# A change to a kernel

A Trainium2 kernel in raw Bass. Each change is traced through the code before it is run; then its result is given, and at the end why.

## The inputs

From the reference program:

~~~python
D_MODEL = 1024
BATCH = 1
SEQ = 512
DEPTH = 2
N_MIXERS = 2
N_A_LAYERS = (DEPTH + 1) // 2
N_B_LAYERS = DEPTH // 2
RMS_EPS = 1e-6
LRU_WIDTH = D_MODEL
LRU_HEADS = 4
LRU_BLOCK = LRU_WIDTH // LRU_HEADS
CONV_WIDTH = 4
LRU_C = 8.0
RWKV_HEAD = 64
RWKV_HEADS = D_MODEL // RWKV_HEAD
DECAY_LORA = 64
AAA_LORA = 64
GATE_LORA = 128
RWKV_GN_EPS = 64e-5
MEM_LEN = 256
MEM_HEADS = 4
MEM_HEAD_DIM = D_MODEL // MEM_HEADS
D_FF = 4 * D_MODEL
DEPTH_2 = 1
N_MEM = 256
EPS = 1e-6
HEAD_DIM = 64
DIL_PATTERNS = ((128, 1), (512, 4), (2048, 16))
N_GROUPS = len(DIL_PATTERNS)
ATTN_SLOTS = 4
ATTN_HEADS = N_GROUPS * ATTN_SLOTS
ATTN_WIDTH = ATTN_HEADS * HEAD_DIM
ATTN_OUT = ATTN_SLOTS * HEAD_DIM
ROT_DIM = HEAD_DIM // 4
ROPE_THETA = 500000.0
CONV_WIDTH_2 = 768
CONV_K = 3
MEM_HEAD_DIM_2 = 128
MEM_WIDTH = MEM_HEADS * MEM_HEAD_DIM_2
N_BRANCH = 3
IN_COLS = sum(IN_SIZES)
IN_SPLITS = tuple(int(c) for c in np.cumsum(IN_SIZES)[:-1])
N_EXPERT_GROUPS = 4
EXPERTS_PER_GROUP = 8
def setup_inputs(seed=0):
    out = dict(first_inputs(seed))
    for name, value in second_inputs(seed + 1).items():
        if name != "x":
            out[name + "_2"] = value
    return out
def setup_inputs(seed=0):
    import zlib
    import numpy as np
    out = dict(_drawn_inputs(seed))
    spreads = {}
    factors = {'a_gate_b': 7.372,
     'b_w1': 8.0,
     'b_w2': 8.0,
     'b_gn_b': 8.0,
     'g_mem_2': 8.0,
     'g_qn_attn_2': 8.0,
     'g_kn_attn_2': 8.0,
     'g_qn_mem_2': 8.0,
     'g_kn_mem_2': 8.0,
     'b_router_group_2': 33.897,
     'b_router_expert_2': 42.78,
     'g_ffn_2': 5.077}
    for name, (base, spread) in spreads.items():
        noise = np.random.default_rng([zlib.crc32(name.encode()), seed]).standard_normal(out[name].shape)
        drawn = base * np.exp(spread * noise) if base else spread * noise
        out[name] = __import__('jax').numpy.asarray(drawn.astype(out[name].dtype))
    for name, factor in factors.items():
        out[name] = (out[name] * factor).astype(out[name].dtype)
    return out
~~~

## The kernel

This version passes the check below. Parts that the changes do not touch are left out, as marked.

~~~python
from contextlib import ExitStack
import numpy as np
import concourse.bass as bass
from concourse import mybir
F32 = mybir.dt.float32
I32 = mybir.dt.int32
F32R = mybir.dt.float32r
U32 = mybir.dt.uint32
ALU = mybir.AluOpType
ACT = mybir.ActivationFunctionType
AX_X = mybir.AxisListType.X
P = 128
D = 1024
T = 512
DT = D // P
TT = T // P
# ... lines 17 to 26 left out
DECAY = float(np.exp(np.float32(-0.5)))
# ... lines 28 to 30 left out
EF = 512
CAP = 64
# ... lines 33 to 39 stand in the diff
    cols, at = {}, 0
    for name, n in [
# ... lines 42 to 49 left out
PCOL, NPAR = param_columns()
def const_columns():
    cols, width = {}, {}
    for region, name, n in [
        ("all", "ident", 128), ("all", "ones", 128), ("all", "blk", 128),
        ("B", "reset", 512), ("B", "gmask", 512),
# ... lines 56 to 62 stand in the diff
    return cols, width
CCOL, CWIDTH = const_columns()
def constants():
    c = {r: np.zeros((P, w), np.float32) for r, w in CWIDTH.items()}
    def put(name, a):
        region, at, n = CCOL[name]
        c[region][:, at:at + n] = a
    i = np.arange(P)
    put("ident", np.eye(P))
    put("ones", 1.0)
    put("blk", (i[:, None] // HD == i[None] // HD))
    put("reset", (np.arange(T) % CH != 0)[None].repeat(P, 0))
# ... lines 75 to 85 left out
    inv = np.float32(500000.0) ** (-np.arange(0, 16, 2, dtype=np.float32) / np.float32(16))
    put("inv", np.where(d < 16, inv[d % 8], 0.0)[:, None])
    put("ropeon", (d < 16)[:, None])
    put("ropeoff", (d >= 16)[:, None])
    put("tri", i[:, None] < i[None])
    same_class = i[None] - i[:, None]
    put("m1", np.concatenate([np.where(np.abs(4 * same_class + c) <= 64, 0.0, -BIG)
                              for c in range(-3, 4)], 1))
    put("m23", np.concatenate([np.where(np.abs(same_class) <= 64, 0.0, -BIG),
                               np.where(same_class % 4 == 0, 0.0, -BIG)], 1))
    put("tie", (64.0 - np.arange(32))[None].repeat(P, 0))
    put("extra", np.arange(NX)[None].repeat(P, 0))
    put("first", (CAP * np.arange(32))[None].repeat(P, 0))
# ... lines 99 to 104 stand in the diff
                 after=None, split=False):
        self.split = split
        self.name, self.src, self.cols, self.kind, self.evac = name, src, cols, kind, evac
# ... lines 108 to 112 left out
        self.after = after
# ... lines 114 to 123 left out
SHARED = {
# ... lines 125 to 143 left out
                        "sine_ready"],
    "heads_products": ["key_summed", "head_summed", "rotated", "scale_spread"],
# ... lines 146 to 160 stand in the diff
def program(nc, a, out, phases, known):
    ctx = ExitStack()
    with ctx:
# ... lines 164 to 170 left out
        def mark(name, key, by=1):
            s = sem(name)
            given[GROUP.get(name, name)] += by
            assert (name, key) not in marked, (name, key)
            marked[name, key] = given[GROUP.get(name, name)]
            return s, by
        def at(name, key):
            if known is None:
                return sem(name), 1
            v = known[name, key]
            return at(*v) if isinstance(v, tuple) else (sem(name), v)
        def sb(name, shape, dt=F32):
            return ctx.enter_context(nc.sbuf_tensor(name, shape, dt))
# ... lines 184 to 189 left out
        X = sb("X", [P, DT, T])
# ... lines 191 to 200 left out
        SC, SCP = both("SC", [P, 6, T])
        SQ = SC[:, 0:2, :]
        TMP = SC[:, 2:4, :]
        RS = SC[:, 4, :]
        LW = SC[:, 5, :]
        LB = sb("LB", [P, 2, T])
        comp = sb("comp", [P, 56])
        Pc = sb("Pc", [P, 8, T // CH])
        small = sb("small", [P, 256])
        eps_sb = sb("eps_sb", [P, 8])
        BK = ctx.enter_context(nc.psum_tensor("product_banks", [P, 4, T], F32))
        banks = [BK[:, i, :] for i in range(4)]
# ... lines 213 to 221 stand in the diff
        flat = Wr.rearrange("p r n -> p (r n)")
        def tile(n, k=None):
            return A[:, n, :] if k is None else A[:, n:n + k, :]
        def pc(name, j=0, n=1):
            first, _ = PCOL[name]
            return par[:, first + j:first + j + n]
        def cc(name, a0=0, n=None):
            r, first, m = CCOL[name]
            return con[r][:, first + a0:first + a0 + (m if n is None else n)]
# ... lines 231 to 247 left out
        def memory_plan(i, tag, after=None):
# ... lines 249 to 309 left out
        for tag in ("a0", "a1_"):
            if tag + "q" in by_name:
                q0 = tile0[tag + "q"]
                late, first = tiles[q0 + 7], tiles[q0 + 8:q0 + 10]
# ... lines 314 to 357 left out
        for name, free in (("w_o", ("rb_kept", (TT - 1, 7))), ("cx", ("masked", (NU_ - 1, 1)))):
            if name in split0:
                first = next(s for s in range(split0[name], len(split_uses)) if parts_slot[s] == 2)
# ... lines 361 to 372 left out
        def weights_high(act, upto):
            for s in range(highs[0], min(upto + 1, len(split_uses))):
                g = split_from[s][0]
                act.wait_ge(*at(f"weights_in_slot{g % RING}", g))
# ... lines 377 to 408 left out
        def load_weights(sp, names=None):
            g = 0
            for L in plan:
                for n, c in enumerate(L.chunks):
                    if g >= RING:
                        sp.wait_ge(*at(*chunk_uses[g - RING]))
                    if L.after:
                        sp.wait_ge(*at(*L.after))
# ... lines 417 to 419 left out
                    sp.dma_start(dst, src).then_inc(*mark(f"weights_in_slot{g % RING}", g, 16))
# ... lines 421 to 429 left out
        def slot_of(pe, name, n, kk, ww):
            g = chunk0[name] + n
            pe.wait_ge(*at(f"weights_in_slot{g % RING}", g))
# ... lines 433 to 526 left out
        def await_product(eng, name, t):
            eng.wait_ge(*at("products_done", (name, t)))
# ... lines 529 to 574 left out
        def norm_sum(pe, n, first=0, last=DT - 1, width=T):
# ... lines 576 to 676 left out
        def link(dve, ins):
            chain[0] += 1
            ins.then_inc(sem("vector_step"), 1)
            dve.wait_ge(sem("vector_step"), chain[0])
# ... lines 681 to 691 left out
        def lru_act(act):
# ... lines 693 to 725 left out
            for j in range(8):
# ... lines 727 to 732 left out
                nc.scalar.activation(tile(24 + j), tile(24 + j), ACT.Exp,
                                     scale=small[:, 16 + j:17 + j]).then_inc(
# ... lines 735 to 746 left out
            for j in range(8):
                ps = take_product(act, "w_out", j, ahead=(j < 7))
                branch_square(act, "l0o", j, ps[:, :], bias=pc("b_out", j))
                nc.scalar.activation(tile(24 + j), ps[:, :], ACT.Identity, scale=gain(0, 1)(j),
                                     bias=small[:, 24 + j:25 + j]).then_inc(
# ... lines 752 to 842 left out
        def value_rows(tag, m, c0, n):
            first = 12 if tag == "c" else 52
# ... lines 845 to 899 left out
        def softmax_act(act, tag, h, scale):
# ... lines 901 to 903 left out
            for q in range(TT):
                nc.scalar.activation(probs(h)[:, q, :], scores[:, q, :], ACT.Exp,
                                     bias=small[:, 32 + 4 * (h % 2) + q:33 + 4 * (h % 2) + q],
                                     scale=scale,
                                     accum_out=small[:, 40 + 4 * (h % 2) + q:41 + 4 * (h % 2) + q]).then_inc(
# ... lines 909 to 979 left out
        def softmax_max_dve(dve, tag, h, scale):
            m0 = 32 + 4 * (h % 2)
# ... lines 982 to 1103 left out
        def own_max_dve(dve, h):
            m0 = 32 + 4 * (h % 2)
# ... lines 1106 to 1110 left out
        def own_exp_act(act, h):
# ... lines 1112 to 1114 left out
            for q in range(TT):
                nc.scalar.activation(probs(h)[:, q, :], scores[:, q, :], ACT.Exp,
                                     bias=small[:, 32 + 4 * (h % 2) + q:33 + 4 * (h % 2) + q],
                                     scale=query_scale(h, q),
                                     accum_out=small[:, 40 + 4 * (h % 2) + q:41 + 4 * (h % 2) + q]).then_inc(
# ... lines 1120 to 1198 left out
        def rope_pe(pe, n):
# ... lines 1200 to 1208 left out
            pe.matmul((B6, B7)[n % 2][:, :], cc("rot"), tile(i), start=True, stop=True).then_inc(
# ... lines 1210 to 1285 left out
        def dil_mask_dve(dve, i):
# ... lines 1287 to 1291 left out
            for g, (a0, w, mask) in enumerate(((0, T, cc("m1", (3 - n) * P, T)),
                                               (T, 2 * P, cc("m23")))):
                nc.vector.tensor_tensor_reduce(
                    out=unit_scores(i)[:, a0:a0 + w], in0=score_banks(i)[:, a0:a0 + w], in1=mask,
                    scale=1.0, scalar=-3e38, op0=ALU.add, op1=ALU.max,
                    accum_out=small[:, c0 + g:c0 + g + 1]).then_inc(*mark("masked", (i, g)))
# ... lines 1298 to 1314 left out
        def dil_exp_act(act, i):
            c0 = 64 + 8 * (i % 3)
            act.wait_ge(*at("dil_max_ready", i))
            nc.scalar.activation(unit_scores(i), unit_scores(i), ACT.Exp,
                                 bias=small[:, c0 + 4:c0 + 5], scale=0.125,
                                 accum_out=small[:, c0 + 5:c0 + 6]).then_inc(
# ... lines 1321 to 1428 left out
        def second_dve(dve):
            if "B" not in phases:
                memory_norm(dve, "c")
            nc.vector.memset(small[:, 254:255], 0.0).then_inc(*mark("residual_free", 0))
# ... lines 1433 to 1476 left out
            for b in range(3):
                for j in range(8):
                    dve.wait_ge(*at("products_read_by_act", (f"gate{b}", j)))
# ... lines 1480 to 1500 left out
        lbf = LB.rearrange("p a t -> p (a t)")
        tmf = TMP.rearrange("p a t -> p (a t)")
# ... lines 1503 to 1522 left out
        HR = flat[:, 0:4096].rearrange("p (m n) -> p m n", m=TT)
        XR = H.rearrange("p a t -> p (a t)")[:, 0:4096].rearrange("p (m n) -> p m n", m=TT)
        XS = [flat[:, 4096 + 1024 * s:5120 + 1024 * s] for s in range(2)]
# ... lines 1526 to 1528 left out
        YR = [flat[:, 2048 + 1024 * s:3072 + 1024 * s] for s in range(2)]
        def onehot_dve(dve, shifted, n, dst):
            v = TIEV[:, :, 0:n]
            link(dve, nc.vector.tensor_scalar(v, shifted, 0.0, None, ALU.is_equal))
            link(dve, nc.vector.tensor_tensor(
                v, v, cc("tie", 0, n)[:, None, :].broadcast_to([P, 4, n]), ALU.mult))
            link(dve, nc.vector.tensor_reduce(TIEM, v, AX_X, ALU.max))
            link(dve, nc.vector.tensor_tensor(dst, v, TIEM[:, :, None].broadcast_to([P, 4, n]),
                                              ALU.is_equal))
# ... lines 1538 to 1544 stand in the diff
        def gained_act(act, t):
            act.wait_ge(*at("products_read_by_dve", ("wout2", t)))
            nc.scalar.activation(hn(t), X[:, t, :], ACT.Copy, scale=pc("g_ffn", t)).then_inc(
                *mark("gained_ready", t))
            if 3 <= t < DT - 1:
                act.wait_ge(*at("squares_added", ("h2", t - 2)))
            nc.scalar.activation(square_of_row(t), X[:, t, :], ACT.Square).then_inc(
                *mark("squares_ready", ("h2", t)))
        def row_squares_dve(dve, t):
            dve.wait_ge(*at("squares_ready", ("h2", t)))
            if t > 1:
                dve.wait_ge(*at("squares_added", ("h2", t - 1)))
            nc.vector.tensor_tensor(LW, square_of_row(t), LW, ALU.add).then_inc(
                *mark("squares_added", ("h2", t)))
# ... lines 1559 to 1571 left out
        def route_dve(dve):
# ... lines 1573 to 1615 left out
            link(dve, nc.vector.tensor_reduce(NB, TMPB.rearrange("p c n -> p n c"), AX_X, ALU.add))
            link(dve, nc.vector.tensor_tensor_scan(BEND, ones[:, 0:32], NB, 0.0, ALU.mult, ALU.add))
            link(dve, nc.vector.tensor_tensor(BST, BEND, NB, ALU.subtract))
            link(dve, nc.vector.tensor_tensor(JUMP, BST, cc("beyond"), ALU.add))
            ranks = S2[:, 1, 0:128].rearrange("p (m n) -> p m n", m=4)
            link(dve, nc.vector.tensor_scalar(OVER, ranks, float(CAP), float(CAP), ALU.is_ge,
                                              ALU.mult))
            link(dve, nc.vector.tensor_tensor(
                OVER, OVER, JUMP[:, None, :].broadcast_to([P, 4, 32]), ALU.mult))
            link(dve, nc.vector.tensor_tensor(
                DEST, ranks, cc("first")[:, None, :].broadcast_to([P, 4, 32]), ALU.add))
            link(dve, nc.vector.tensor_tensor(DEST, DEST, OVER, ALU.add))
# ... lines 1628 to 1635 stand in the diff
            link(dve, ins)
            for m in range(TT):
                ins = nc.vector.scalar_tensor_tensor(
                    out=FIRST[:, m, :], in0=cc("place"), scalar=DSUMS[1][:, m:m + 1],
                    in1=FIRST[:, m, :], op0=ALU.is_equal, op1=ALU.add)
            ins.then_inc(*mark("first_places_ready", 0))
            link(dve, nc.vector.tensor_tensor(
                CMP, BEND[:, None, :].broadcast_to([P, NX, NE]),
                cc("extra")[:, :, None].broadcast_to([P, NX, NE]), ALU.is_le))
            link(dve, nc.vector.tensor_reduce(BF_, CMP, AX_X, ALU.add))
            link(dve, nc.vector.tensor_scalar(BF_, BF_, float(P), cc("row"), ALU.mult, ALU.add))
            nc.vector.tensor_copy(wrow[:, 0:NX], BF_).then_inc(*mark("extras_known", 0))
            dve.wait_ge(*at("margin_exp_ready", 0))
            link(dve, nc.vector.tensor_reduce(SMG, EXG, AX_X, ALU.add))
            link(dve, nc.vector.tensor_scalar(wts[:, 0:4], EX, 1.0, None, ALU.add))
# ... lines 1651 to 1656 stand in the diff
                                 bias=eps_col(EPS)).then_inc(*mark("row_root_ready", 0))
            def rows(key, dst, **kw):
                for m in range(TT):
                    for g in range(2):
                        act.wait_ge(*at("turned", (key, m, g)))
                        nc.scalar.activation(dst[:, m, g * 512:(g + 1) * 512],
                                             (B6, B7)[g][:, :], ACT.Copy,
                                             **{n: v(m) for n, v in kw.items()}).then_inc(
                            *mark("rows_ready", (key, m, g)))
            act.wait_ge(*at("row_scale_ready", 0))
            rows("h2", HR, scale=lambda m: RSC[:, m:m + 1])
# ... lines 1668 to 1681 left out
        def route_pe(pe):
            pe.wait_ge(*at("squares_added", ("h2", DT - 2)))
            row_sums_pe(pe, LW, False)
            router_pe(pe, DT - 1)
            pe.wait_ge(*at("squares_ready", ("h2", DT - 1)))
# ... lines 1687 to 1689 left out
            for m in range(TT):
                for k in range(m + 1):
                    pe.matmul(S2[:, 1, 32 * m:32 * m + 32], ones if k < m else cc("tri"),
# ... lines 1693 to 1696 left out
            turn_rows_pe(pe, xt, "xr", lambda m, g: [("rows_ready", ("xr", m - 1, g) if m else
                                                      ("h2", 3, g))])
        def first_rows_pe(pe):
            pe.wait_ge(*at("first_places_ready", 0))
            pe.wait_ge(*at("rows_ready", ("xr", TT - 1, 1)))
            for k in range(8):
                for m in range(TT):
                    mm = pe.matmul((B6, B7)[k // 4][:, (k % 4) * P:(k % 4 + 1) * P],
# ... lines 1705 to 1727 stand in the diff
        STAGES = [("gate", 0), ("up", 0)]
        for b in range(1, len(PAIRS)):
            STAGES += [("gate", b), ("up", b), ("down", b - 1)]
        STAGES += [("down", len(PAIRS) - 1)]
        LOADS = [(kind, b, h) for kind, b in STAGES for h in range(halves(b))]
        LOAD_AT = {key: g for g, key in enumerate(LOADS)}
        def unit_slot(key):
            place = (2, 3, 4, 5, 6, 0, 1, 7)[LOAD_AT[key] % RINGW]
            return X[:, :, :] if place == 7 else A[:, 8 * place:8 * place + 8, :]
        def unit_rows(key):
            v = unit_slot(key)
            return v.rearrange("p (k a) t -> p k (a t)", k=4) if key[0] == "down" else v
        def unit_ready(pe, key):
            who = "extra" if PAIRS[key[1]][0] == "extra" else "unit"
            pe.wait_ge(*at(f"{who}_loaded{LOAD_AT[key] % RINGW}", key))
# ... lines 1743 to 1746 left out
        def slot_free(eng, key):
            g = LOAD_AT[key]
            if g >= RINGW:
                kind, b, _ = LOADS[g - RINGW]
                eng.wait_ge(*at("unit_used", (kind, b)))
            elif "C" in phases:
                eng.wait_ge(*at(*SLOT_FREE[g]))
        EXPERT_W = {"gate": a.w_gate_2[0], "up": a.w_up_2[0], "down": a.w_down_2[0]}
        def load_main(sp, key):
            kind, b, h = key
            slot_free(sp, key)
            e = 2 * PAIRS[b][1] + h
            src = EXPERT_W[kind][e].rearrange("(p k) n -> p k n", p=P)
            sp.dma_start(unit_rows(key), src).then_inc(
                *mark(f"unit_loaded{LOAD_AT[key] % RINGW}", key, 16))
        def load_extra(pool, key):
            kind, b, h = key
            slot_free(pool, key)
            x = 2 * PAIRS[b][1] + h
            src = EXPERT_W[kind].rearrange("e (p k) n -> (e p) (k n)", p=P)
            pool.indirect_dma_start(
                out=unit_slot(key).rearrange("p k t -> p (k t)"), out_offset=None, in_=src,
# ... lines 1769 to 1793 stand in the diff
            for g in range(2):
                for i in range(4):
                    mm = pe.transpose((B6, B7)[g][:, i * P:(i + 1) * P],
                                      XS[b % 2][:, 4 * g + i:D:DT], ident)
            mm.then_inc(*mark("pair_rows_turned", b))
        def pair_product_pe(pe, kind, b):
            for h in range(halves(b)):
                unit_ready(pe, (kind, b, h))
            for k in range(8):
                for h in range(halves(b)):
                    r = slice(CAP * h, CAP * h + CAP)
                    mm = pe.matmul(BK[r, 0 if kind == "gate" else 1, :],
                                   XT[b % 2][:, k * P + CAP * h:k * P + CAP * h + CAP],
                                   unit_rows((kind, b, h))[:, k, :], start=(k == 0),
                                   stop=(k == 7))
            mm.then_inc(*mark("unit_used", (kind, b)))
        def pair_gate_pe(pe, b):
# ... lines 1811 to 1813 left out
            else:
                pe.wait_ge(*at("rows_known", 0))
# ... lines 1816 to 1827 left out
        def pair_down_pe(pe, b):
# ... lines 1829 to 1831 left out
            if b:
                pe.wait_ge(*at("pair_output_ready", (b - 1, 1)))
# ... lines 1834 to 1841 left out
            mm.then_inc(*mark("unit_used", ("down", b)))
        def experts_pe(pe):
            last = len(PAIRS) - 1
            first_rows_pe(pe)
            for b in range(len(PAIRS)):
# ... lines 1847 to 1849 left out
                if b < last:
# ... lines 1851 to 1854 left out
            hidden_turn_pe(pe, last)
            pair_down_pe(pe, last)
        def pair_rows_act(act, b):
            act.wait_ge(*at("pair_rows_turned", b))
            if b >= 2:
                act.wait_ge(*at("unit_used", ("up", b - 2)))
# ... lines 1861 to 1874 stand in the diff
            act.wait_ge(*at("hidden_turned", b))
            if b >= 2:
                act.wait_ge(*at("unit_used", ("down", b - 2)))
            nc.scalar.activation(HT[b % 2], S2[:, 0, :], ACT.Copy).then_inc(
                *mark("hidden_turned_ready", b))
        def pair_out_act(act, b):
            act.wait_ge(*at("unit_used", ("down", b)))
            if b >= 2:
                act.wait_ge(*at(f"pair_stored{b % 2}", b - 2))
# ... lines 1884 to 1892 stand in the diff
            for b in range(len(PAIRS)):
                pair_silu_act(act, b)
                if b:
                    hidden_turn_act(act, b - 1)
                if b < last:
# ... lines 1898 to 1900 left out
            hidden_turn_act(act, last)
            pair_out_act(act, last)
        def experts_dve(dve):
            for b in range(len(PAIRS)):
                dve.wait_ge(*at("silu_ready", b))
                dve.wait_ge(*at("unit_used", ("up", b)))
                nc.vector.tensor_tensor(HROW[b % 2], BK[:, 1, :], HROW[b % 2], ALU.mult).then_inc(
# ... lines 1908 to 1929 stand in the diff
                        in1=XR[:, m, :], op0=ALU.mult, op1=ALU.add)
                    if k == 0:
                        link(dve, ins)
                    else:
                        ins.then_inc(*mark("token_done", m))
        def store_sp(sp):
            for m in range(TT):
                sp.wait_ge(*at("token_done", m))
                sp.dma_start(out[m * P:(m + 1) * P, :], XR[:, m, :]).then_inc(
                    *mark(f"output_stored{m}", 0, 16))
            for m in range(TT):
                sp.wait_ge(*at(f"output_stored{m}", 0))
        def memory_ahead(tag):
            return tag == "m1" and "C" in phases
        def mlp_act(act, i, tag, prev):
            early_parts_act(act, tag + "n", gain(i, 4), x_ready(prev), arena(40))
            for h in range(2):
                up = f"{tag}up{h}"
                def rectified(j):
                    z = tile(40 + j % 4)
                    act.wait_ge(*at("products_read_by_dve", (up, j)))
                    alink(act, nc.scalar.activation(z, z, ACT.Square))
                    high_part(act, (up, j), high(j), z, [])
                for j in range(16):
                    take_product(act, up, j)
                    if h == 0 and j == SIDE - 1:
                        norm_root(act, tag + "n")
                        for t in range(SIDE - 1):
# ... lines 1958 to 1965 stand in the diff
                    norm_root(act, "cm", width=M)
                if h == 0:
# ... lines 1968 to 1991 left out
        def mlp_dve(dve, i, tag):
            norm_rstd(dve, tag + "n")
            for h in range(2):
                up, down = f"{tag}up{h}", f"{tag}down{h}"
                for j in range(17):
                    if j < 16:
                        ps = await_product(dve, up, j)
# ... lines 1999 to 2046 left out
        def mix_act(act, m):
            i, name = MIX[m]
            for t in range(8):
# ... lines 2050 to 2052 left out
                    act.wait_ge(*at("products_done", LASTMM[MIX[m - 2][1]]))
                nc.scalar.activation(mixbuf(m, t), hn(t), ACT.Copy,
                                     scale=comp[:, i * 8 + t:i * 8 + t + 1]).then_inc(
# ... lines 2056 to 2070 stand in the diff
                kw = {} if bias is None else {"bias": pc(bias, j)}
                nc.scalar.activation(dst(j), ps[0:rows, :], func, **kw).then_inc(
                    *mark("products_read_by_act", (name, j)))
        def rwkv_act(act, prev):
# ... lines 2075 to 2081 stand in the diff
            mix_act(act, 2)
            take(act, "w1", lambda j: LW[0:64, :], ACT.Tanh, n=1, rows=64)
# ... lines 2084 to 2088 left out
            take(act, "a1", lambda j: LB[0:64, 0, :], ACT.Copy, n=1, rows=64)
            mix_act(act, 5)
            take(act, "a2", arena(32), ACT.Sigmoid, "a0")
            take(act, "g1", lambda j: LB[:, 1, :], ACT.Sigmoid, n=1)
# ... lines 2093 to 2111 left out
            for j in range(8):
# ... lines 2113 to 2123 left out
                nc.scalar.activation(Pc[:, j, :], tile(40 + j)[:, CH - 1:T:CH], ACT.Copy).then_inc(
# ... lines 2125 to 2408 left out
        def chunk_dve(dve, tl, c):
# ... lines 2410 to 2419 left out
            for g in range(2):
# ... lines 2421 to 2426 left out
                nc.vector.tensor_tensor(new, new, Pc[:, 4 * g:4 * g + 4, n:n + 1]
                                        .broadcast_to([P, 4, HD]), ALU.mult).then_inc(
# ... lines 2429 to 2440 left out
        def rwkv_pe(pe):
# ... lines 2442 to 2448 left out
            for m, (i, name) in enumerate(MIX):
# ... lines 2450 to 2453 left out
                first = {"r": "r", "w": "w1", "k": "k_", "a": "a1", "v": "v_", "g": "g1"}[name]
# ... lines 2455 to 2472 left out
            for tl in range(TT):
                rows_pe(pe, tl)
                pe.wait_ge(*at("rows_ready", (tl, 2, 1)))
# ... lines 2476 to 2487 left out
        def rows_pe(pe, tl):
            for n, src in enumerate((AT_, BT_, KT_)):
                for g in range(2):
                    if n:
                        pe.wait_ge(*at("rows_ready", (tl, n - 1, g)))
                    elif tl == 0:
                        pe.wait_ge(*at("rows_ready", ("v", TT - 1, g)))
# ... lines 2495 to 2498 left out
        def turn_pe(pe, src, ready, _, key):
            for m in range(TT):
                for g in range(2):
                    for r in ready(g):
                        pe.wait_ge(*at(*r))
                    if m:
                        pe.wait_ge(*at("rows_ready", (key, m - 1, g)))
# ... lines 2506 to 2509 left out
        def rwkv_dve(dve):
# ... lines 2511 to 2514 left out
            nc.vector.memset(small[:, 255:256], 0.0).then_inc(*mark("complements_ready", 0))
# ... lines 2516 to 2685 left out
        def _(sp):
            for i in range(4):
                sp.dma_start(X[:, 2 * i:2 * i + 2, :], a.xT[:, 2 * i:2 * i + 2, :]).then_inc(
                    *mark(f"loaded_x{i}", 0, 16))
# ... lines 2690 to 2695 stand in the diff
            pool.dma_start(par[:, :], a.par).then_inc(*mark("loaded_par", 0, 16))
            pool.dma_start(con["all"][:, :], a.conall).then_inc(*mark("loaded_conall", 0, 16))
# ... lines 2698 to 2725 left out
            if "C" in phases:
# ... lines 2727 to 2733 left out
                pool.dma_start(tile(20).bitcast(I32), pos).then_inc(
# ... lines 2735 to 2739 left out
                pool.dma_start(BR[:, 0:4], a.b_router_group_2.broadcast_to([P, 4])).then_inc(
                    *mark("loaded_router_bias", 0, 16))
                pool.dma_start(BR[:, 4:36], a.b_router_expert_2.broadcast_to([P, 32])).then_inc(
                    *mark("loaded_router_bias2", 0, 16))
                for n in ("cq", "qa", "ka", "cx", "cc", "cb", "gate0", "gate1", "gate2", "wout2"):
                    split_weights(pool, n)
            if "D" in phases:
                third_uses = [s for s in range(len(split_uses)) if parts_slot[s] == 2]
# ... lines 2748 to 2761 stand in the diff
                lru_act(act)
                attend_act(act, 0, "a0", "l0o", 1.0 / 16, 4, 2, None, None, None)
                mlp_act(act, 0, "m0", "a0x")
# ... lines 2765 to 2773 left out
            if phases[-1] == "C":
                act.wait_ge(*at("products_read_by_dve", ("wout2", 7)))
                act.dma_start(out, X[:, :, :]).then_inc(*mark("output_stored", 0, 16))
                act.wait_ge(*at("output_stored", 0))
            elif phases[-1] != "D":
                act.wait_ge(*at("residual_ready", ({"A": "m0x", "B": "m1x"}[phases[-1]], 7)))
                act.dma_start(out, X[:, :, :]).then_inc(*mark("output_stored", 0, 16))
                act.wait_ge(*at("output_stored", 0))
# ... lines 2782 to 2798 left out
        def _(dve):
            if "D" in phases:
                nc.vector.memset(LB[:, :, :], 0.0).then_inc(*mark("zeros_set", 0))
# ... lines 2802 to 2849 left out
def kernel(**inputs):
# ... lines 2851 to 2854 left out
    def build(known):
        nc = bacc.Bacc("TRN2", target_bir_lowering=False, num_devices=1)
        a = SimpleNamespace(**{n: nc.dram_tensor(f"in_{n}", v.shape, mybir.dt.from_np(v.dtype),
                                                 kind="ExternalInput").ap()
# ... lines 2859 to 2865 left out
    got = r.results[0]["out_dram"]
# ... lines 2867 to 2869 left out
~~~

## The check

Each version is built for the chip and then run in the instruction-level simulator with its race detector on. The run must end, and the outputs must be finite and agree with the reference within bounds. A version can fail by a data race, a semaphore race, a deadlock, NaN or inf, wrong values, a read of memory that it has not written, or a refusal by the build. The simulator fills memory that was never written with NaN and refuses most reads of bytes that still belong to an earlier tile.

## Change 1, to the kernel above

~~~diff
--- before.py
+++ after.py
@@ -33,7 +33,8 @@
 NX = 2 * T // (CAP + 1)
 NPAIR = NE // 2
 XPAIR = (NX + 1) // 2
-NROW = (NPAIR + XPAIR) * P
+NCOL = NPAIR + XPAIR
+NO_ROW = 65536.0
 UNIT = 8 * T
 RINGW = 8
 def param_columns():
@@ -56,7 +57,7 @@
         ("C", "rot", 128), ("C", "inv", 1), ("C", "ropeon", 1), ("C", "ropeoff", 1),
         ("C", "m1", 896), ("C", "m23", 256),
         ("D", "tri", 128), ("D", "tie", 32), ("D", "extra", NX), ("D", "first", 32),
-        ("D", "beyond", 32), ("D", "row", 1), ("D", "place", 128),
+        ("D", "beyond", 32), ("D", "row", 1), ("D", "place", 128), ("D", "token", 8),
     ]:
         cols[name] = (region, width.get(region, 0), n)
         width[region] = width.get(region, 0) + n
@@ -99,6 +100,7 @@
     put("beyond", (NE - 1.0 - np.arange(32))[None].repeat(P, 0))
     put("row", i[:, None])
     put("place", i[None].repeat(P, 0))
+    put("token", i[:, None] + P * np.arange(8)[None] - NO_ROW)
     return c
 class Lin:
     def __init__(self, name, src, cols, k=D, kind="chan", evac="act", w=None, rows=TT,
@@ -146,15 +148,16 @@
     "branches_by_act": ["branch_scaled", "projected"],
     "routing_by_vector": ["row_scale_ready", "group_shifted", "margin_ready", "choices_ready",
                           "extras_known", "rows_known", "first_places_ready", "hidden_ready",
-                          "token_done"],
+                          "row_ids_ready", "token_done"],
     "routing_by_scalar": ["gained_ready", "row_root_ready", "group_exp_ready", "margin_exp_ready"],
     "routing_sums": ["router_done", "row_squares_summed"],
     "routing_products": ["ranks_done"],
     "experts_by_scalar": ["pair_rows_ready", "silu_ready", "hidden_turned_ready",
                           "pair_output_ready"],
     "experts_products": ["pair_rows_turned", "hidden_turned"],
-    **{f"tokens_moved{j}": [f"scattered{j}", f"gathered{j}"] for j in range(8)},
-    **{f"sync_moved{j}": [f"weights_in_slot{j}", f"output_stored{j}"] for j in range(TT)},
+    **{f"sync_moved{j}": [f"weights_in_slot{j}", f"h2_stored{j}", f"outputs_loaded{j}",
+                          f"output_stored{j}"]
+       for j in range(TT)},
     "parts_by_vector": ["part_source_ready", "low_part_ready"],
 }
 GROUP = {kind: group for group, kinds in SHARED.items() for kind in kinds}
@@ -213,9 +216,13 @@
         wts = sb("wts", [P, 8])
         rows_of = sb("rows_of", [P, 8], I32)
         wrow = sb("wrow", [P, 16], I32)
+        row_ids = sb("row_ids", [P, NCOL])
+        from_row = sb("from_row", [P, NCOL], I32)
+        to_row = sb("to_row", [P, NCOL], I32)
         if "D" in phases:
-            xs_dram = nc.dram_tensor("expert_rows", (NROW, D), F32, kind="Internal").ap()
-            ys_dram = nc.dram_tensor("expert_outputs", (NROW, D), F32, kind="Internal").ap()
+            h2_dram = nc.dram_tensor("token_rows", (T, D), F32, kind="Internal").ap()
+            id_dram = nc.dram_tensor("row_ids_table", (P * NCOL, 1), F32, kind="Internal").ap()
+            ys_dram = nc.dram_tensor("expert_outputs", (2 * T, D), F32, kind="Internal").ap()
         S2 = ctx.enter_context(nc.psum_tensor("score_banks", [P, 2, T], F32))
         B6 = ctx.enter_context(nc.psum_tensor("turn_bank", [P, T], F32))
         B7 = ctx.enter_context(nc.psum_tensor("stat_bank", [P, T], F32))
@@ -1538,7 +1545,11 @@
         def wide(v, n):
             return v[:, :, None].broadcast_to([P, 4, n])
         RSC = small[:, 240:244]
-        DSUMS = [lbf[:, 1000:1004], lbf[:, 1004 + NX:1008 + NX]]
+        DS = tmf[:, 992:1000]
+        DSUMS = [DS[:, 4 * k:4 * k + 4] for k in range(2)]
+        COLUMN, PLACE = tmf[:, 1000:1008], tmf[:, 1008:1016]
+        STEPS = tmf[:, 0:8 * (NCOL - 1)].rearrange("p (j c) -> p j c", j=8)
+        SROW, GROW = tmf[:, 192:192 + NCOL], tmf[:, 224:224 + NCOL]
         FIRST = SQ[:, 0, :].rearrange("p (m r) -> p m r", m=TT)
         def square_of_row(t):
             return LW if t == 0 else SQ[:, 1, :] if t == DT - 1 else (B6, B7)[t % 2][:, :]
@@ -1628,8 +1639,15 @@
             for k in range(2):
                 link(dve, nc.vector.tensor_tensor(oe[k], oe[k], DEST, ALU.mult))
                 link(dve, nc.vector.tensor_reduce(DSUMS[k], oe[k], AX_X, ALU.add))
-                link(dve, nc.vector.tensor_copy(rows_of[:, 4 * k:4 * k + 4], DSUMS[k]))
-            nc.vector.memset(small[:, 253:254], 0.0).then_inc(*mark("rows_known", 0))
+            link(dve, nc.vector.tensor_scalar(PLACE, DS, CAP / P, None, ALU.mult))
+            link(dve, nc.vector.tensor_tensor(
+                STEPS, PLACE[:, :, None].broadcast_to([P, 8, NCOL - 1]),
+                cc("first")[:, None, 1:NCOL].broadcast_to([P, 8, NCOL - 1]), ALU.is_ge))
+            link(dve, nc.vector.tensor_reduce(COLUMN, STEPS, AX_X, ALU.add))
+            link(dve, nc.vector.tensor_scalar(COLUMN, COLUMN, 1.0 - P * NCOL, None, ALU.mult))
+            link(dve, nc.vector.scalar_tensor_tensor(out=COLUMN, in0=DS, scalar=float(NCOL),
+                                                     in1=COLUMN, op0=ALU.mult, op1=ALU.add))
+            nc.vector.tensor_copy(rows_of[:, :], COLUMN).then_inc(*mark("rows_known", 0))
             for m in range(TT):
                 ins = nc.vector.tensor_scalar(FIRST[:, m, :], cc("place"), DSUMS[0][:, m:m + 1], None,
                                               ALU.is_equal)
@@ -1651,6 +1669,12 @@
             link(dve, nc.vector.tensor_tensor(wts[:, 0:4], wts[:, 0:4], SMG, ALU.mult))
             link(dve, nc.vector.reciprocal(wts[:, 0:4], wts[:, 0:4]))
             link(dve, nc.vector.tensor_tensor(wts[:, 4:8], wts[:, 0:4], EX, ALU.mult))
+            dve.wait_ge(*at("row_ids_loaded", 0))
+            link(dve, nc.vector.tensor_scalar(SROW, row_ids[:, :], NO_ROW, None, ALU.add))
+            link(dve, nc.vector.tensor_scalar(GROW, SROW, float(T), float(-T), ALU.is_ge, ALU.mult))
+            link(dve, nc.vector.tensor_tensor(GROW, GROW, SROW, ALU.add))
+            nc.vector.tensor_copy(to_row[:, :], SROW)
+            nc.vector.tensor_copy(from_row[:, :], GROW).then_inc(*mark("row_ids_ready", 0))
         def route_act(act):
             act.wait_ge(*at("row_squares_summed", 0))
             nc.scalar.activation(RSC, S2[:, 1, 256:260], ACT.Sqrt, scale=1.0 / D,
@@ -1705,23 +1729,21 @@
                                    HR[:, m, k:D:DT], FIRST[:, m, :], start=(m == 0),
                                    stop=(m == TT - 1))
             mm.then_inc(*mark("pair_rows_turned", 0))
-        def scatter_pool(pool):
+        def ids_pool(pool):
             pool.wait_ge(*at("rows_known", 0))
-            pool.wait_ge(*at("rows_ready", ("h2", 3, 1)))
-            pool.wait_ge(*at("scratch_cleared", PIECES - 1))
-            for k in range(2):
-                for m in range(TT):
-                    j = 4 * k + m
-                    pool.indirect_dma_start(
-                    out=xs_dram, out_offset=bass.IndirectOffsetOnAxis(
+            pool.wait_ge(*at("ids_cleared", 0))
+            for j in range(8):
+                pool.indirect_dma_start(
+                    out=id_dram, out_offset=bass.IndirectOffsetOnAxis(
                         ap=rows_of[:, j:j + 1].bitcast(U32), axis=0),
-                    in_=HR[:, m, :], in_offset=None).then_inc(*mark(f"scattered{j}", 0, 16))
+                    in_=cc("token", j, 1), in_offset=None).then_inc(
+                        *mark("id_scattered", j, 16))
         PAIRS = []
         for i in range(0, NPAIR, 2):
             PAIRS += [("main", i), ("extra", i // 2), ("main", i + 1)]
-        def first_row(b):
+        def column(b):
             kind, i = PAIRS[b]
-            return (i if kind == "main" else NPAIR + i) * P
+            return i if kind == "main" else NPAIR + i
         def halves(b):
             kind, i = PAIRS[b]
             return 1 if kind == "extra" and 2 * i + 1 >= NX else 2
@@ -1769,25 +1791,59 @@
                 in_offset=bass.IndirectOffsetOnAxis(ap=wrow[:, x:x + 1].bitcast(U32), axis=0),
                 bounds_check=NE * P - 1, oob_is_err=False).then_inc(
                 *mark(f"extra_loaded{LOAD_AT[key] % RINGW}", key, 16))
-        def load_rows(eng, b):
-            eng.dma_start(XS[b % 2], xs_dram[first_row(b):first_row(b) + P, :]).then_inc(
-                *mark(f"pair_rows_loaded{b % 2}", b, 16))
+        def rows_in_pool(pool, b):
+            c = column(b)
+            pool.indirect_dma_start(
+                out=XS[b % 2], out_offset=None, in_=h2_dram,
+                in_offset=bass.IndirectOffsetOnAxis(ap=from_row[:, c:c + 1].bitcast(U32), axis=0),
+                bounds_check=T - 1, oob_is_err=False).then_inc(
+                    *mark(f"pair_rows_loaded{b % 2}", b, 16))
+        def rows_out_pool(pool, b):
+            c = column(b)
+            pool.wait_ge(*at("pair_output_ready", (b, 1)))
+            pool.indirect_dma_start(
+                out=ys_dram,
+                out_offset=bass.IndirectOffsetOnAxis(ap=to_row[:, c:c + 1].bitcast(U32), axis=0),
+                in_=YR[b % 2], in_offset=None, bounds_check=2 * T - 1, oob_is_err=False).then_inc(
+                    *mark(f"pair_stored{b % 2}", b, 16))
         def experts_sp(sp):
             early = [key for key in LOADS[:RINGW] if PAIRS[key[1]][0] == "main"]
             for key in early:
                 load_main(sp, key)
-            for j in range(8):
-                sp.wait_ge(*at(f"scattered{j}", 0))
-            load_rows(sp, 1)
-            load_rows(sp, 2)
+            for m in range(TT):
+                sp.wait_ge(*at("rows_ready", ("h2", m, 1)))
+                sp.dma_start(h2_dram[m * P:(m + 1) * P, :], HR[:, m, :]).then_inc(
+                    *mark(f"h2_stored{m}", 0, 16))
+            sp.wait_ge(*at("id_scattered", 7))
+            sp.dma_start(row_ids[:, :], id_dram.rearrange("(p c) a -> p (c a)", p=P)).then_inc(
+                *mark("row_ids_loaded", 0, 16))
             for key in LOADS:
                 if PAIRS[key[1]][0] == "main" and key not in early:
                     load_main(sp, key)
-        def extras_pool(pool):
+        def experts_pool(pool):
+            last = len(PAIRS) - 1
+            def extras_in(*stages):
+                for key in LOADS:
+                    g = LOAD_AT[key]
+                    place = LOADS[g - RINGW][0:2] if g >= RINGW else None
+                    if PAIRS[key[1]][0] == "extra" and place in stages:
+                        load_extra(pool, key)
             pool.wait_ge(*at("extras_known", 0))
-            for key in LOADS:
-                if PAIRS[key[1]][0] == "extra":
-                    load_extra(pool, key)
+            extras_in(None)
+            pool.wait_ge(*at("row_ids_ready", 0))
+            for m in range(TT):
+                pool.wait_ge(*at(f"h2_stored{m}", 0))
+            rows_in_pool(pool, 1)
+            rows_in_pool(pool, 2)
+            for b in range(len(PAIRS)):
+                extras_in(("gate", b))
+                if b + 3 <= last:
+                    pool.wait_ge(*at("pair_rows_turned", b + 1))
+                    rows_in_pool(pool, b + 3)
+                extras_in(("up", b), ("down", b - 1))
+                if b:
+                    rows_out_pool(pool, b - 1)
+            rows_out_pool(pool, last)
         def pair_turn_pe(pe, b):
             pe.wait_ge(*at(f"pair_rows_loaded{b % 2}", b))
             pe.wait_ge(*at("pair_rows_ready", (b - 1, 1)))
@@ -1861,14 +1917,12 @@
             for g in range(2):
                 nc.scalar.activation(XT[b % 2][:, g * T:(g + 1) * T], (B6, B7)[g][:, :],
                                      ACT.Copy).then_inc(*mark("pair_rows_ready", (b, g)))
-            if 0 < b < len(PAIRS) - 2:
-                load_rows(act, b + 2)
         def pair_silu_act(act, b):
             act.wait_ge(*at("unit_used", ("gate", b)))
             if b >= 2:
                 act.wait_ge(*at("hidden_turned", b - 2))
-            for j in range(8) if b == 0 else ():
-                act.wait_ge(*at(f"scattered{j}", 0))
+            for m in range(TT) if b == 0 else ():
+                act.wait_ge(*at(f"h2_stored{m}", 0))
             nc.scalar.activation(HROW[b % 2][:, :], BK[:, 0, :], ACT.Silu).then_inc(
                 *mark("silu_ready", b))
         def hidden_turn_act(act, b):
@@ -1884,9 +1938,6 @@
             for n in range(2):
                 nc.scalar.activation(YR[b % 2][:, n * T:(n + 1) * T], BK[:, 2 + n, :],
                                      ACT.Copy).then_inc(*mark("pair_output_ready", (b, n)))
-            act.wait_ge(*at("pair_output_ready", (b, 1)))
-            act.dma_start(ys_dram[first_row(b):first_row(b) + P, :], YR[b % 2]).then_inc(
-                *mark(f"pair_stored{b % 2}", b, 16))
         def experts_act(act):
             last = len(PAIRS) - 1
             pair_rows_act(act, 0)
@@ -1908,22 +1959,19 @@
                     *mark("hidden_ready", b))
         def got(k, m):
             return A[:, 8 * k:8 * k + 8, :].rearrange("p (m a) t -> p m (a t)", m=TT)[:, m, :]
-        def gather_pool(pool):
-            pool.wait_ge(*at("unit_used", ("down", len(PAIRS) - 1)))
+        def outputs_sp(sp):
+            sp.wait_ge(*at("unit_used", ("down", len(PAIRS) - 1)))
             for b in (len(PAIRS) - 2, len(PAIRS) - 1):
-                pool.wait_ge(*at(f"pair_stored{b % 2}", b))
+                sp.wait_ge(*at(f"pair_stored{b % 2}", b))
             for m in range(TT):
                 for k in range(2):
                     j = 4 * k + m
-                    pool.indirect_dma_start(
-                    out=got(k, m), out_offset=None, in_=ys_dram,
-                    in_offset=bass.IndirectOffsetOnAxis(ap=rows_of[:, j:j + 1].bitcast(U32),
-                                                        axis=0)).then_inc(
-                        *mark(f"gathered{j}", 0, 16))
+                    sp.dma_start(got(k, m), ys_dram[j * P:(j + 1) * P, :]).then_inc(
+                        *mark(f"outputs_loaded{m}", k, 16))
         def combine_dve(dve):
             for m in range(TT):
                 for k in range(2):
-                    dve.wait_ge(*at(f"gathered{4 * k + m}", 0))
+                    dve.wait_ge(*at(f"outputs_loaded{m}", 1))
                     dve.wait_ge(*at("rows_ready", ("xr", 3, 1)))
                     ins = nc.vector.scalar_tensor_tensor(
                         out=XR[:, m, :], in0=got(k, m), scalar=wts[:, 4 * k + m:4 * k + m + 1],
@@ -1958,8 +2006,8 @@
                             rectified(t)
                     if h or j >= SIDE - 1:
                         rectified(j)
-                    if tag == "m0" and "D" in phases and j % 2 and 8 * h + j // 2 < PIECES:
-                        clear_scratch(act, 8 * h + j // 2)
+                    if tag == "m0" and "D" in phases and h == 0 and j == 1:
+                        clear_ids(act)
                     if h and j >= 8 and memory_ahead(tag):
                         norm_square(act, "cm", j - 8, memory("c", j - 8), [("loaded_c", 0)], M)
                 if h and memory_ahead(tag):
@@ -2056,15 +2104,10 @@
                     *mark("mix_started", (m, t)))
             if m in MIX_PARTS:
                 mix_parts_act(act, m)
-        PIECES = 12
-        def clear_scratch(act, piece):
-            n = NROW // P // PIECES
+        def clear_ids(act):
             act.wait_ge(*at("zeros_set", 0))
-            act.dma_start(xs_dram[piece * n * P:(piece + 1) * n * P, :]
-                          .rearrange("(b p) n -> p b n", p=P),
-                          LB.rearrange("p a t -> p (a t)")[:, None, :]
-                          .broadcast_to([P, n, D])).then_inc(
-                *mark("scratch_cleared", piece, 16))
+            act.dma_start(id_dram.rearrange("(p c) a -> p (c a)", p=P), LB[:, 0, 0:NCOL]).then_inc(
+                *mark("ids_cleared", 0, 16))
         def take(act, name, dst, func, bias=None, n=8, rows=P):
             for j in range(n):
                 ps = take_product(act, name, j)
@@ -2075,7 +2118,7 @@
             norm_squares(act, "l1n", xt, x_ready(prev))
             first_highs(act, "r")
             if "D" in phases:
-                act.wait_ge(*at("scratch_cleared", PIECES - 1))
+                act.wait_ge(*at("ids_cleared", 0))
             mix_act(act, 0)
             mix_act(act, 1)
             take(act, "r", arena(0), ACT.Copy)
@@ -2690,6 +2733,7 @@
             load_weights(sp)
             if "D" in phases:
                 experts_sp(sp)
+                outputs_sp(sp)
                 store_sp(sp)
         @block.gpsimd
         def _(pool):
@@ -2748,14 +2792,12 @@
                 pool.wait_ge(*at("products_done", split_uses[third_uses[-1]]))
                 pool.dma_start(shared[:, 0:CWIDTH["D"]], a.conD).then_inc(
                     *mark("loaded_conD", 0, 16))
-                scatter_pool(pool)
-                extras_pool(pool)
-                gather_pool(pool)
+                ids_pool(pool)
+                experts_pool(pool)
         @block.scalar
         def _(act):
             if "D" in phases and "A" not in phases:
-                for piece in range(PIECES):
-                    clear_scratch(act, piece)
+                clear_ids(act)
             act.wait_ge(*at("constants_set", 0))
             act.wait_ge(*at("loaded_par", 0))
             if "A" in phases:
~~~

### Trace

1. Hunks in order.
   - Constants: `NCOL`, `NO_ROW = 65536.0` and an 8-column "token" constant in region D.
   - Groups: `tokens_moved*` goes. `sync_moved{j}` gains `h2_stored{j}` and `outputs_loaded{j}`. `row_ids_ready` joins `routing_by_vector`.
   - Buffers: `row_ids`, `from_row`, `to_row`. DRAM `token_rows`, `row_ids_table` and a 1024-row `expert_outputs`.
   - Scratch: `DSUMS` moves from `lbf` to `tmf`. `COLUMN`, `PLACE`, `STEPS`, `SROW`, `GROW` are new.
   - Vector: table index into `rows_of`, later the two index tables.
   - Pool: scatters ids, gathers rows into `XS`, loads extras, scatters `YR`.
   - SP: stores `HR`, loads `row_ids`, loads the outputs.
   - Act: loses its row DMAs, and silu 0 waits `h2_stored`. Twelve scratch clears become one `clear_ids`.

2. Sizes. NX = 1024 // 65 = 15, XPAIR = 8, NPAIR = 16, NCOL = 24, and the table has 3072 entries. Region D is 128+32+15+32+32+1+128+8 = 376 columns, while region B is at least 1024. Three tables add 3 × 96 = 288 bytes per partition.

3. Is the table index right? `PLACE` = DS/2 is compared with `cc("first")[1:24]` = 64c, which is DS >= 128c, so the sum is floor(DS/128). `COLUMN` becomes col·(1−3072) + 24·DS = 24·(DS−128·col) + col.
   - DS = 0 gives 0.
   - DS = 130 gives −3071 + 3120 = 49 = 24·2 + 1.
   - The largest overflow row lies below 47·64 = 3008: col 23, p < 64, below 3072.
   - Values stay below 2^24, so fp32 is exact. The load view `(p c) a -> p (c a)` matches p·24 + c.

4. Are the ids right? "token" column j holds i + 128j − 65536. After `SROW` adds 65536, a filled slot holds s = 512k + token and a cleared slot holds 65536. `GROW` subtracts 512 for s >= 512; an empty slot gives 65024, above T−1 = 511. `to_row` keeps 65536, above 1023. Every s in 0..1023 is held once, so all of `ys_dram` is written before the load. `got(k, m)` reads rows j·128 with j = 4k + m and meets `wts[:, 4k+m]`. The indices agree.

5. Who orders the id table? `clear_ids` waits `zeros_set` and reads `LB[:, 0, 0:24]`; `rwkv_act` waits `ids_cleared` before its later LB writes. `ids_pool` waits `ids_cleared` and `rows_known`. The token constant comes from the D load, and vector's `cc("first")` use before `rows_known` already needs it. Eight scatters put 8 × 16 = 128 on `id_scattered`, and SP waits key 7, the full 128. The Trainium skill warns about partial counts of shared DMA semaphores; this is the full total.

6. Are grouped SP semaphores ambiguous? On `sync_moved{m}`, SP marks weights (on `sync_moved0` and `sync_moved1` alone), then h2 store, then two output loads, then the final store. The h2 store follows `rows_ready`, which needs all products of the weights. Output loads follow `unit_used ("down", last)`, long after the h2 waiters. `combine_dve` waits `(m, 1)`, the total of both loads, even for k = 0. `output_stored` follows `token_done`. No wait can be filled by a later increment.

7. Are `to_row` and `from_row` complete? `to_row` has no increment and `from_row` has one. The queue is strict FIFO (Trainium skill, PSUM page), and the later Vector copy marks `row_ids_ready`. The four `FIRST` writes also put one increment on the last. Both sources, `SROW` and `GROW`, are linked before their copies.

8. XS lifetime. Pool loads rows 1 and 2 after all h2 stores. Trip b = 0 waits turned(1), then loads row 3 into XS[1], whose last reader was turn 1. Trip 10 waits turned(11) and loads 13. len(PAIRS) is 24, last = 23: trip 20 loads 23 and trips 21 to 23 load none. Each parity semaphore is consumed by the turn before the next increment.

9. Does YR or HROW overwrite HR while it is being stored? `YR[0]` is flat[2048:3072], which is HR block 2. `pair_silu_act(0)` waits all four `h2_stored`, and `pair_out_act(0)` comes later on Act. The new guard covers the store, and PE reads HR before `pair_rows_turned` 0.

10. YR reuse: `pair_out_act(b)` waits `pair_stored{b%2}` of b−2, now Pool's completion. `rows_out_pool(b)` waits `pair_output_ready (b,1)`. Output b = 0 leaves in Pool trip 1, b = 10 in trip 11, b = 23 after the loop. `outputs_sp` waits pairs 22 and 23, whose cumulative values cover every earlier pair of each parity.

11. Can Pool deadlock? Loads 4 to 7 are extras for gate 1 and up 1, issued by `extras_in(None)`. Eight loads back is normally four stages: down(b−1) replaces up(b−1), issued in trip b−1; up(b+1) replaces gate b, issued first in trip b. A one-half pair only reaches further back. Turn b+1 needs row load b+1, made in trip b−2. Output b−1 is waited after the extras freed by up b and down b−1 have gone. In trip 10, output 9 needs down 9, whose unit replaced up 9. No cycle shows. Lines 1847 to 1854 are left out but for `if b < last:`, and `STAGES` gives the order of gate, up and down alone.

12. Can SP and vector deadlock? Vector waits `row_ids_loaded` after marking `rows_known`, `first_places_ready` and `extras_known`. SP needs `rows_ready ("h2", m, 1)`, which follows `row_scale_ready`, and the id scatter, which needs `rows_known`. The early main loads wait `SLOT_FREE`, whose entries are left out; nothing printed ties them to `row_ids_ready`.

13. What do empty slots contain? XS rows with index 65024 are skipped and keep older bytes of `flat`, that is, weights. A finite stale row adds nothing elsewhere, and a product row stays in its own row until its output is skipped. The XS range belongs to the long-used weight buffer `Wr`; its layout lines are left out. Stale unit weights times stale rows are finite and far from overflow. Garbage outputs are never scattered.

14. Do the new `tmf` ranges hit live data? DS 992:1000, COLUMN 1000:1008, PLACE 1008:1016, STEPS 0:184, SROW 192:216 and GROW 224:248 are mutually disjoint, and FIRST is in SQ, outside TMP. Lines 1503 to 1522, which place the other temporaries, are left out; no collision is printed.

15. Do unordered scatters into `ys_dram` collide? Destination ids are unique over all pairs, and skipped rows write nothing. Index columns are [P, 1] int32 viewed as uint32, issued from Pool, as indirect DMA requires.

16. Weighing: index arithmetic, semaphores, buffer reuse and queue order close on printed lines. The riskiest new access is PE's read of XS rows skipped by the bounds check, held finite by earlier weights and confined by row independence. The forecast is that the version passes.

Verdict before the run: it passes the check (chance of passing: 80 in 100).

### Result

The version passed the check. It also gave the right result on a Trainium2 chip.

## Why change 1 passed

A near version failed with a semaphore race:

~~~text
SemaphoreRace: DVE (I-25952) waits for semaphore $104 sync_moved0 >= 1504, which can be met by SP (I-631) (incremented it to 1504) and also by SP (I-632) (incremented it to 1520): on hardware the wait may pass after either.
~~~

From that version to this one:

~~~diff
--- before.py
+++ after.py
@@ -157,5 +157,5 @@
     "experts_products": ["pair_rows_turned", "hidden_turned"],
     **{f"sync_moved{j}": [f"weights_in_slot{j}", f"h2_stored{j}", f"outputs_loaded{j}",
-                          f"outputs_loaded{4 + j}", f"output_stored{j}"]
+                          f"output_stored{j}"]
        for j in range(TT)},
     "parts_by_vector": ["part_source_ready", "low_part_ready"],
@@ -1968,9 +1968,9 @@
                     j = 4 * k + m
                     sp.dma_start(got(k, m), ys_dram[j * P:(j + 1) * P, :]).then_inc(
-                        *mark(f"outputs_loaded{j}", 0, 16))
+                        *mark(f"outputs_loaded{m}", k, 16))
         def combine_dve(dve):
             for m in range(TT):
                 for k in range(2):
-                    dve.wait_ge(*at(f"outputs_loaded{4 * k + m}", 0))
+                    dve.wait_ge(*at(f"outputs_loaded{m}", 1))
                     dve.wait_ge(*at("rows_ready", ("xr", 3, 1)))
                     ins = nc.vector.scalar_tensor_tensor(
~~~

The easiest place to break was the pair of output loads for one token block. Both increment one semaphore by 16 and SP issues them back to back: `*mark(f"outputs_loaded{m}", k, 16)`. `combine_dve` now waits for `at(f"outputs_loaded{m}", 1)` before either `got(k, m)` is read, so it asks for the total of both loads.

The near version kept `outputs_loaded{j}` and `outputs_loaded{4 + j}` in the same `sync_moved{j}` group, but the k = 0 pass waited for the first load's value alone. The message gives DVE waiting for `sync_moved0 >= 1504`, met by I-631 (to 1504) or I-632 (to 1520). These are likely the k = 0 and k = 1 loads of block 0. The DMA page of the Trainium skill gives the rule: two DMAs in flight on one semaphore can fill each other's counts, and only the full sum proves both landed. At 1520 neither load can be missing.

The final store adds to the group only after `token_done`, which follows that wait. The weight and h2 increments come earlier: the h2 stores wait for `rows_ready`, and the output loads for `unit_used`. The eight id scatters are handled the same way: SP waits for key 7, 8 × 16 = 128.

The trace in hindsight. The forecast was right. Step 6 decided it: it noted that `(m, 1)` is the total of both loads "even for k = 0", exactly what the near version lacked. Step 13 is false where it says skipped rows "keep older bytes of `flat`, that is, weights": that is sure only for the first loads, b = 1 and 2. From b = 3 on, `XS[b % 2]` was loaded for pair b−2, so a skipped row keeps what that buffer held then, which may be a token row. Step 13 also rested on the left-out layout of `Wr`, step 12 on `SLOT_FREE`, step 14 on the left-out temporaries, and step 5 on the unprinted wait for the D constants. The passing run settles these for the tested inputs.

To carry over. When several DMAs in flight are put on one shared semaphore, check that every reader waits for the sum of all increments that can be outstanding together, including the reader that needs only the first transfer.
